# Start-up rework: embedding tile layout and loads, PE warm-up matmuls, split constant loading, and build order

A Trainium2 kernel in Tile, reviewed for correctness before it was run.

## The reference

~~~python
import math
import jax, jax.numpy as jnp
from jax import lax
import numpy as np
D_MODEL = 2048
BATCH = 1
SEQ = 256
DEPTH = 2
N_META = 16
BLOCK = 128
WINDOW = 128
META_PAD = BLOCK - N_META
HEAD_DIM = 64
N_Q_HEADS = 16
N_KV_HEADS = 4
Q_PER_KV = N_Q_HEADS // N_KV_HEADS
ATTN_WIDTH = N_Q_HEADS * HEAD_DIM
KV_WIDTH = N_KV_HEADS * HEAD_DIM
SSM_WIDTH = D_MODEL // 2
SSM_GROUP = 16
SSM_GROUPS = SSM_WIDTH // SSM_GROUP
SSM_STATE = 64
DT_MIN = 1e-3
DT_MAX = 1e-1
D_FF = 4 * D_MODEL
N_BUCKETS = 32
MAX_DISTANCE = 128
DN_ALPHA = (2 * DEPTH) ** 0.25
DN_BETA = (8 * DEPTH) ** -0.25
LN_EPS = 1e-5
NEG_INF = -1e30
IN_WIDTH = ATTN_WIDTH + 2 * KV_WIDTH + SSM_WIDTH + 2 * D_MODEL
SPLITS = [ATTN_WIDTH, ATTN_WIDTH + KV_WIDTH, ATTN_WIDTH + 2 * KV_WIDTH,
          ATTN_WIDTH + 2 * KV_WIDTH + SSM_WIDTH]
kernel_name = 'hybrid_s5_swa_gated_deepnorm'
def layer_norm(x, g, b):
    xf = x.astype(jnp.float32)
    mu = jnp.mean(xf, axis=-1, keepdims=True)
    xc = xf - mu
    var = jnp.mean(xc * xc, axis=-1, keepdims=True)
    y = xc * lax.rsqrt(var + LN_EPS) * g.astype(jnp.float32) + b.astype(jnp.float32)
    return y.astype(x.dtype)
def t5_bucket(dist):
    n = jnp.maximum(dist, 0)
    max_exact = N_BUCKETS // 2
    nf = jnp.maximum(n, 1).astype(jnp.float32)
    large = max_exact + (jnp.log(nf / max_exact) / math.log(MAX_DISTANCE / max_exact)
                         * (N_BUCKETS - max_exact)).astype(jnp.int32)
    large = jnp.minimum(large, N_BUCKETS - 1)
    return jnp.where(n < max_exact, n, large)
def band_layout(n_blocks):
    blk = jnp.arange(n_blocks, dtype=jnp.int32)[:, None]
    j = jnp.arange(BLOCK, dtype=jnp.int32)[None, :]
    q_pos = blk * BLOCK + j
    k_meta = jnp.broadcast_to(j, (n_blocks, BLOCK))
    k_prev = (blk - 1) * BLOCK + j
    k_pos = jnp.concatenate([k_meta, k_prev, q_pos], axis=1)
    dist = q_pos[:, :, None] - k_pos[:, None, :]
    kp = k_pos[:, None, :]
    is_meta_seg = (jnp.arange(3 * BLOCK) < BLOCK)[None, None, :]
    meta_ok = kp >= META_PAD
    real_ok = (kp >= BLOCK) & (dist < WINDOW)
    valid = (dist >= 0) & jnp.where(is_meta_seg, meta_ok, real_ok)
    return dist, valid
def sliding_window_attention(q, k, v, attn_bias, sinks):
    b, lp, _ = q.shape
    nb = lp // BLOCK
    q = q.reshape(b, nb, BLOCK, N_KV_HEADS, Q_PER_KV, HEAD_DIM)
    def bands(t):
        t = t.reshape(b, nb, BLOCK, N_KV_HEADS, HEAD_DIM)
        meta = jnp.broadcast_to(t[:, :1], t.shape)
        prev = jnp.pad(t[:, :-1], ((0, 0), (1, 0), (0, 0), (0, 0), (0, 0)))
        return jnp.concatenate([meta, prev, t], axis=2)
    kb, vb = bands(k), bands(v)
    s = jnp.einsum('bnqkgd,bnskd->bnkgqs', q, kb).astype(jnp.float32) * (HEAD_DIM ** -0.5) + attn_bias
    sink = sinks.astype(jnp.float32).reshape(1, 1, N_KV_HEADS, Q_PER_KV, 1, 1)
    m = jnp.maximum(jnp.max(s, axis=-1, keepdims=True), sink)
    p = jnp.exp(s - m)
    p = p / (jnp.sum(p, axis=-1, keepdims=True) + jnp.exp(sink - m))
    o = jnp.einsum('bnkgqs,bnskd->bnqkgd', p.astype(vb.dtype), vb)
    return o.reshape(b, lp, ATTN_WIDTH)
def s5_mixer(u, lam_re, lam_im, log_step, b_re, b_im, c_re, c_im, d_skip, w_glu):
    bsz, L, _ = u.shape
    uf = u.astype(jnp.float32).reshape(bsz, L, SSM_GROUPS, SSM_GROUP)
    lr, li = lam_re.astype(jnp.float32), lam_im.astype(jnp.float32)
    dt = jnp.exp(log_step.astype(jnp.float32))[:, None]
    decay = jnp.exp(lr * dt)
    ar, ai = decay * jnp.cos(li * dt), decay * jnp.sin(li * dt)
    den = lr * lr + li * li
    nr, ni = ar - 1.0, ai
    zr = (nr * lr + ni * li) / den
    zi = (ni * lr - nr * li) / den
    br_, bi_ = b_re.astype(jnp.float32), b_im.astype(jnp.float32)
    bbar_re = zr[..., None] * br_ - zi[..., None] * bi_
    bbar_im = zr[..., None] * bi_ + zi[..., None] * br_
    xr = jnp.einsum('blgp,gnp->blgn', uf, bbar_re)
    xi = jnp.einsum('blgp,gnp->blgn', uf, bbar_im)
    a_r = jnp.broadcast_to(ar, (1, L) + ar.shape)
    a_i = jnp.broadcast_to(ai, (1, L) + ai.shape)
    def combine(e1, e2):
        a1r, a1i, b1r, b1i = e1
        a2r, a2i, b2r, b2i = e2
        return (a1r * a2r - a1i * a2i,
                a1r * a2i + a1i * a2r,
                a2r * b1r - a2i * b1i + b2r,
                a2r * b1i + a2i * b1r + b2i)
    _, _, hr, hi = lax.associative_scan(combine, (a_r, a_i, xr, xi), axis=1)
    y = (jnp.einsum('blgn,gpn->blgp', hr, c_re.astype(jnp.float32))
         - jnp.einsum('blgn,gpn->blgp', hi, c_im.astype(jnp.float32))
         + d_skip.astype(jnp.float32) * uf)
    y = jax.nn.gelu(y.reshape(bsz, L, SSM_WIDTH))
    y = y * jax.nn.sigmoid(y @ w_glu.astype(jnp.float32))
    return y.astype(u.dtype)
def hybrid_layer(h, attn_bias, in_proj, gate_b, sinks, lam_re, lam_im, log_step, b_re, b_im,
                 c_re, c_im, d_skip, w_glu, w_attn_up, w_ssm_up, w_out, ln_mix_g, ln_mix_b,
                 w_mlp_up, w_mlp_down, ln_mlp_g, ln_mlp_b):
    z = h @ in_proj
    q, k, v, u, g = jnp.split(z, SPLITS, axis=-1)
    gates = jax.nn.sigmoid((g + gate_b).astype(jnp.float32)).astype(h.dtype)
    g_attn, g_ssm = jnp.split(gates, 2, axis=-1)
    pad = ((0, 0), (META_PAD, 0), (0, 0))
    y_attn = sliding_window_attention(jnp.pad(q, pad), jnp.pad(k, pad), jnp.pad(v, pad),
                                      attn_bias, sinks)[:, META_PAD:]
    y_ssm = s5_mixer(u, lam_re, lam_im, log_step, b_re, b_im, c_re, c_im, d_skip, w_glu)
    mixed = (g_attn * (y_attn @ w_attn_up) + g_ssm * (y_ssm @ w_ssm_up)) @ w_out
    h = layer_norm(DN_ALPHA * h + mixed, ln_mix_g, ln_mix_b)
    f = jnp.square(jax.nn.relu(h @ w_mlp_up)) @ w_mlp_down
    return layer_norm(DN_ALPHA * h + f, ln_mlp_g, ln_mlp_b)
def setup_inputs(seed: int = 0) -> dict:
    key = jax.random.key(seed)
    ks = jax.random.split(key, 32)
    f32 = jnp.float32
    def nrm(k, shape, scale):
        return jax.random.normal(k, shape, f32) * scale
    G, N, P = SSM_GROUPS, SSM_STATE, SSM_GROUP
    n_idx = jnp.arange(N, dtype=f32)
    return {
        'x': nrm(ks[0], (BATCH, SEQ, D_MODEL), 1.0),
        'meta_tokens': nrm(ks[1], (N_META, D_MODEL), 1.0),
        'ln_emb_g': 1.0 + nrm(ks[2], (D_MODEL,), 0.02),
        'ln_emb_b': nrm(ks[3], (D_MODEL,), 0.02),
        'rel_bias': nrm(ks[4], (N_BUCKETS, N_Q_HEADS), 0.5),
        'in_proj': nrm(ks[5], (DEPTH, D_MODEL, IN_WIDTH), D_MODEL ** -0.5),
        'gate_b': nrm(ks[6], (DEPTH, 2 * D_MODEL), 0.02),
        'attn_sinks': nrm(ks[7], (DEPTH, N_Q_HEADS), 0.5),
        'ssm_lambda_re': -0.5 + nrm(ks[8], (DEPTH, G, N), 0.01),
        'ssm_lambda_im': math.pi * n_idx + nrm(ks[9], (DEPTH, G, N), 0.01),
        'ssm_log_step': jax.random.uniform(ks[10], (DEPTH, G), f32, math.log(DT_MIN), math.log(DT_MAX)),
        'ssm_b_re': nrm(ks[11], (DEPTH, G, N, P), (2 * P) ** -0.5),
        'ssm_b_im': nrm(ks[12], (DEPTH, G, N, P), (2 * P) ** -0.5),
        'ssm_c_re': nrm(ks[13], (DEPTH, G, P, N), 0.5 ** 0.5),
        'ssm_c_im': nrm(ks[14], (DEPTH, G, P, N), 0.5 ** 0.5),
        'ssm_d': nrm(ks[15], (DEPTH, G, P), 0.5),
        'ssm_w_glu': nrm(ks[16], (DEPTH, SSM_WIDTH, SSM_WIDTH), SSM_WIDTH ** -0.5),
        'w_attn_up': nrm(ks[17], (DEPTH, ATTN_WIDTH, D_MODEL), ATTN_WIDTH ** -0.5),
        'w_ssm_up': nrm(ks[18], (DEPTH, SSM_WIDTH, D_MODEL), SSM_WIDTH ** -0.5),
        'w_out': nrm(ks[19], (DEPTH, D_MODEL, D_MODEL), DN_BETA * D_MODEL ** -0.5),
        'ln_mix_g': 1.0 + nrm(ks[20], (DEPTH, D_MODEL), 0.02),
        'ln_mix_b': nrm(ks[21], (DEPTH, D_MODEL), 0.02),
        'w_mlp_up': nrm(ks[22], (DEPTH, D_MODEL, D_FF), D_MODEL ** -0.5),
        'w_mlp_down': nrm(ks[23], (DEPTH, D_FF, D_MODEL), DN_BETA * D_FF ** -0.5),
        'ln_mlp_g': 1.0 + nrm(ks[24], (DEPTH, D_MODEL), 0.02),
        'ln_mlp_b': nrm(ks[25], (DEPTH, D_MODEL), 0.02),
    }
def reference(x, meta_tokens, ln_emb_g, ln_emb_b, rel_bias, in_proj, gate_b, attn_sinks,
              ssm_lambda_re, ssm_lambda_im, ssm_log_step, ssm_b_re, ssm_b_im, ssm_c_re, ssm_c_im,
              ssm_d, ssm_w_glu, w_attn_up, w_ssm_up, w_out, ln_mix_g, ln_mix_b,
              w_mlp_up, w_mlp_down, ln_mlp_g, ln_mlp_b):
    bsz, seq, _ = x.shape
    meta = jnp.broadcast_to(meta_tokens[None].astype(x.dtype), (bsz, N_META, D_MODEL))
    h = layer_norm(jnp.concatenate([meta, x], axis=1), ln_emb_g, ln_emb_b)
    n_blocks = (seq + BLOCK) // BLOCK
    dist, valid = band_layout(n_blocks)
    bias = rel_bias.astype(jnp.float32)[t5_bucket(dist)]
    bias = bias.transpose(0, 3, 1, 2).reshape(n_blocks, N_KV_HEADS, Q_PER_KV, BLOCK, 3 * BLOCK)
    attn_bias = jnp.where(valid[:, None, None], bias, NEG_INF)
    for l in range(DEPTH):
        h = hybrid_layer(h, attn_bias, in_proj[l], gate_b[l], attn_sinks[l],
                         ssm_lambda_re[l], ssm_lambda_im[l], ssm_log_step[l],
                         ssm_b_re[l], ssm_b_im[l], ssm_c_re[l], ssm_c_im[l], ssm_d[l],
                         ssm_w_glu[l], w_attn_up[l], w_ssm_up[l], w_out[l],
                         ln_mix_g[l], ln_mix_b[l], w_mlp_up[l], w_mlp_down[l],
                         ln_mlp_g[l], ln_mlp_b[l])
    return h[:, N_META:]
_drawn_inputs = setup_inputs
def setup_inputs(seed=0):
    import zlib
    import numpy as np
    out = dict(_drawn_inputs(seed))
    spreads = {}
    factors = {'ln_emb_b': 2.702,
     'gate_b': 64.0,
     'attn_sinks': 38.423,
     'ssm_lambda_re': 200.0,
     'ssm_w_glu': 4.421,
     'rel_bias': 2.725,
     'ssm_lambda_im': 24.88,
     'ssm_log_step': 27.232,
     'ssm_b_re': 33.992,
     'ssm_b_im': 34.384,
     'ssm_c_re': 34.264,
     'ssm_c_im': 34.624}
    for name, (base, spread) in spreads.items():
        noise = np.random.default_rng([zlib.crc32(name.encode()), seed]).standard_normal(out[name].shape)
        drawn = base * np.exp(spread * noise) if base else spread * noise
        out[name] = __import__('jax').numpy.asarray(drawn.astype(out[name].dtype))
    for name, factor in factors.items():
        out[name] = (out[name] * factor).astype(out[name].dtype)
    return out
~~~

## The kernel before

This version passed the check below.

Parts that the change does not touch are left out, as marked.

~~~python
import math
from contextlib import ExitStack
import numpy as np
import concourse.bass as bass
import concourse.tile as tile
from concourse import mybir
from concourse._compat import with_exitstack
F32 = mybir.dt.float32
F32R = mybir.dt.float32r
I32 = mybir.dt.int32
AF = mybir.ActivationFunctionType
ALU = mybir.AluOpType
AX = mybir.AxisListType
D = 2048
SEQ = 256
DEPTH = 2
N_META = 16
NT = SEQ + N_META
KT = D // 128
N_HEADS = 16
ATTN_W = 1024
SSM_W = 1024
FF = 8192
IN_W = ATTN_W + 512 + SSM_W + 2 * D
C_Q, C_K, C_V, C_U, C_GA, C_GS = 0, 1024, 1280, 1536, 2560, 4608
NA = NT // 2
ALPHA = (2 * DEPTH) ** 0.25
EPS = 1e-5
NEG = -1e30
MAGIC = 12582912.0
NR = 384
NM = 272
NCH = FF // 2 // 128
# ... lines 34 to 46 left out
W = "the next step"
def count(ap):
    n = 1
    for d in ap.shape[1:]:
        n *= d
    return n
class Line:
    LAG = {"pe": 200.0, "act": 130.0, "dve": 130.0, "pool": 130.0, "dma": 2000.0}
    OWN = {"pe": 0.0, "act": 130.0, "dve": 130.0, "pool": 0.0, "dma": 0.0}
    def __init__(self):
        self.free = dict(dict.fromkeys(self.LAG, 0.0), dma=0.0)
        self.slots, self.of = {}, {}
        self.last, self.who = 0.0, "dma"
    def place(self, ap, slot):
        self.of[ap.tensor.name] = self.slots.setdefault(slot, [0.0, "dma", 0.0, "dma"])
    def seen(self, t, who, key):
        return t + self.OWN[who] if who == key else t + self.LAG[who] + (100.0 if key == "pe" else 0.0)
    def written(self, ap, key):
        r = self.of[ap.tensor.name]
        return self.seen(r[0], r[1], key)
    def issue(self, key, args, kw, took):
        ins, outs, start = [], [], self.free[key]
        for i, x in [(i, x) for i, x in enumerate(args)] + list(kw.items()):
# ... lines 70 to 85 left out
class Metered:
    FAST = ("tensor_scalar", "tensor_copy", "tensor_scalar_mul", "tensor_scalar_add", "tensor_scalar_sub", "memset")
    def __init__(self, eng, key, line):
        self.eng, self.key, self.line = eng, key, line
    def __getattr__(self, name):
# ... lines 91 to 114 left out
class Slots:
# ... lines 116 to 124 left out
    def take(self, eng, name):
# ... lines 126 to 129 left out
        return ap
    def free(self, ap):
        for i, x in list(self.held.items()):
            if x == ap.tensor.name:
                del self.held[i]
    def __contains__(self, ap):
        return ap.tensor.name in self.held.values()
class Builder:
    LAND, HL = 4, 3
    SLACK, EARLY = 200.0, 100.0
    BANKS, SIDE, TMPS = 6, 3, 6
    FIRST, SPLIT, LATER, TASK = range(4)
    def __init__(self, ctx, tc, a, out):
# ... lines 143 to 149 left out
        mk = lambda n, **k: ctx.enter_context(tc.tile_pool(name=n, **k))
# ... lines 151 to 153 left out
        bank = lambda shape: lambda tag, name: self.ps.tile(shape, F32, name=name, tag=tag, bufs=1)
        self.banks = Slots(self.line, "bank", self.BANKS, bank([128, 512]))
        self.pair = Slots(self.line, "pair", 1, bank([128, 2, 512]))
        self.tmps = Slots(self.line, "tmp", self.TMPS, lambda tag, name: self.sb.tile([128, NT], F32, name=name, tag=tag, bufs=1))
# ... lines 158 to 163 left out
    def t(self, tag, shape, dt=F32, bufs=1):
        self.n += 1
        tag = self.alias.get(tag, tag)
        ap = self.sb.tile(shape, dt, name=f"{tag}_{self.n}", tag=tag, bufs=bufs)
# ... lines 168 to 172 left out
    def get(self, slots, eng):
# ... lines 174 to 176 left out
        return slots.take(eng, self.n)
    def tmp(self):
        return self.get(self.tmps, "act")
    def psum(self, side=False):
        p = self.get(self.banks, "pe")
        if side:
            self.side.add(p.tensor.name)
        return p
    def free(self, ap):
        self.side.discard(ap.tensor.name)
        for x in (self.banks, self.pair, self.tmps):
            x.free(ap)
    def room(self, slots, n=1, eng="pe"):
        if slots is self.banks and len(self.side) + n > self.SIDE:
            return None
# ... lines 192 to 195 left out
    def mm(self, out, lhsT, rhs, start=True, stop=True):
        self.P.matmul(out, lhsT=lhsT, rhs=rhs, start=start, stop=stop)
    def start(self, gen, first=False):
        self.tasks.insert(0 if first else len(self.tasks), gen)
        self.at[gen], self.rank[gen] = ("dve", 0.0), (self.TASK, None)
        return gen
    def own(self, gen, rank=2, bank=None):
        self.front.append(gen)
        self.rank[gen] = rank, bank
# ... lines 205 to 255 left out
    def play(self, lists, ev):
        at, done = [0] * len(lists), [(0.0, "dma")] * len(lists)
        self.dbg = lambda: [(n, at[n], len(x), x[at[n]][1] if at[n] < len(x) else 0) for n, x in enumerate(lists)]
        while True:
            best, left = None, False
            for n, x in enumerate(lists):
                if at[n] < len(x):
                    left = True
                    eng, need, _, _ = x[at[n]]
                    t = max(self.line.seen(*done[n], eng), self.clk[eng]) if eng != "dma" else 0.0
# ... lines 266 to 270 left out
                    else:
                        if best is None or t < best[0]:
                            best = t, n, eng
            if not left:
                return
            if best is None:
# ... lines 277 to 286 left out
    def run(self, steps):
# ... lines 288 to 293 left out
        def split(i):
            a, b = steps[i].cols
            hi, lo = (self.t(x, [128, 1024], F32R, self.HL)[:, :a * b].rearrange("p (a b) -> p a b", a=a) for x in ("wh", "wo"))
            w = land.pop(i)
            t = max(self.line.written(w, "act"), self.line.seen(*self.line.of[hi.tensor.name][2:], "act"))
            yield lambda: ("act", t) if i >= self.HL or (len(self.H) >= i if i else hasattr(self, "normed")) else None
            self.A.copy(hi, w)
            yield self.after("dve")
            self.V.tensor_tensor(out=lo, in0=w, in1=f32(hi), op=ALU.subtract)
# ... lines 303 to 307 left out
        for i in range(self.HL):
            self.own(split(i), self.SPLIT if i else self.FIRST)
        for i, s in enumerate(steps):
            self.step = i
            self.epoch += 1
            if s.pre:
                s.pre()
            while True:
                try:
                    if s.need:
# ... lines 318 to 324 left out
            if i + self.HL < len(steps):
                self.own(split(i + self.HL), self.SPLIT)
            self.pump()
        while self.front:
            self.force()
        yield
    def gemm(self, w, c0, ms, nk, xs, n, evac, wide=2, r0=0, pre=None, join=True):
        steps, ms = [], list(ms)
        both = join and 2 * n == 512
        def joined(m, p, q):
            yield self.after("act")
            t = self.tmp()[:, :n]
            self.A.copy(t, q)
            yield self.after("dve")
            self.V.tensor_tensor(out=p, in0=p, in1=t, op=ALU.add)
            self.free(t)
            yield from evac(m, p)
        for g in range(0, len(ms), wide):
# ... lines 343 to 345 left out
            for k0 in range(0, nk, ku):
                r, c = r0 + 128 * k0, c0 + 128 * group[0]
                src = w[r:r + 128 * ku, c:c + 128 * len(group)].rearrange("(k p) c -> p k c", p=128)
                def need(k0=k0, ku=ku):
                    for k in range(k0, k0 + ku):
                        xs(k)
                def mm(whi, wlo, k0=k0, ku=ku, ps=ps, group=group):
                    self.phase = k0 / nk
                    for j, m in enumerate(group):
                        if k0 == 0:
                            ps[m] = self.psum()
                        p, c = ps[m][:, :n], slice(128 * j, 128 * j + 128)
                        for i in range(ku):
                            k = k0 + i
                            hi, lo = xs(k)
                            if both:
                                two = fr(hi, 0, [[lo.offset - hi.offset, 2], [1, n]])
                                self.mm(ps[m].rearrange("p (a b) -> p a b", a=2), whi[:, i, c], two, k == 0, False)
                            else:
                                self.mm(p, whi[:, i, c], hi, k == 0, False)
                                self.mm(p, whi[:, i, c], lo, False, False)
                            self.mm(p, wlo[:, i, c], hi, False, k == nk - 1)
                        if k == nk - 1:
                            self.own(joined(m, p, ps[m][:, n:2 * n]) if both else evac(m, p), self.FIRST, p)
                steps.append(Step(src, (ku, 128 * len(group)), mm, need, pre if not steps else None))
        return steps
    def constants(self):
        nc, a = self.nc, self.a
        self.onemean = self.t("onemean", [128, 128])
        self.G.memset(self.onemean, 1.0 / D)
        rows, r2 = self.tmp(), self.tmp()
        put = lambda ap, r, src: self.S.dma_start(out=ap[r[0]:r[1], :128], in_=src)
        for i, nme in enumerate(("ln_mlp_g", "ln_mlp_b")):
            put(r2, (32 * i, 32 * i + 32), a[nme].rearrange("l (m c) -> (l m) c", c=128))
        put(r2, (64, 80), a["ln_emb_g"].rearrange("(m c) -> m c", c=128))
        put(r2, (80, 96), a["ln_emb_b"].rearrange("(m c) -> m c", c=128))
        put(r2, (96, 112), a["ssm_d"].rearrange("l (m g) p -> (l m) (g p)", g=8))
        c = self.cols = self.t("cols", [128, 240])
        gb = self.gb = self.t("gbhl", [128, 2, 128], F32R)
        self.gate_b = lambda l, m: c[:, 32 * l + m:32 * l + m + 1]
        self.gcol = lambda which, l, m: 64 + 64 * which + 16 * l + m
        self.emb_g = lambda m: c[:, 192 + m:193 + m]
        self.emb_b = lambda m: c[:, 208 + m:209 + m]
        self.dcol = lambda l, h: c[:, 224 + 8 * l + h:225 + 8 * l + h]
        yield "pe", self.line.written(r2, "pe")
        p = self.psum(True)
        self.P.transpose(p[:, 128:240], r2[:112, :128], self.ident[:112, :112])
        self.A.copy(c[:, 128:240], p[:, 128:240])
        self.free(p)
        self.free(r2)
        put(rows, (0, 64), a["gate_b"].rearrange("l (m c) -> (l m) c", c=128))
        for i, nme in enumerate(("ln_mix_g", "ln_mix_b")):
            put(rows, (64 + 32 * i, 96 + 32 * i), a[nme].rearrange("l (m c) -> (l m) c", c=128))
        self.par_mask = self.t("parmask", [128, 2])
        self.S.dma_start(out=self.par_mask, in_=a["parity"])
        while self.step < 4:
            yield W
        yield "pe", self.line.written(rows, "pe")
        p = self.psum(True)
        self.P.transpose(p[:, 0:128], rows[:, :128], self.ident)
        self.A.activation(out=c[:, 0:64], in_=p[:, 0:64], func=AF.Copy, scale=0.5)
        self.A.copy(c[:, 64:128], p[:, 64:128])
        self.free(p)
        self.free(rows)
        yield self.after("act")
        self.A.copy(gb[:, 0], c[:, 64:192])
        yield self.after("dve")
        self.V.tensor_tensor(out=gb[:, 1], in0=c[:, 64:192], in1=f32(gb[:, 0]), op=ALU.subtract)
    def bias_vectors(self):
        nc, a = self.nc, self.a
        self.swap = self.t("swap", [128, 128])
        self.S.dma_start(out=self.swap, in_=a["swap"])
        ohf = [self.dbl(i).rearrange("p a b -> p (a b)") for i in (30, 31)]
        self.S.dma_start(out=ohf[0][:33, :NR], in_=a["onehot"][:, :NR])
        self.S.dma_start(out=ohf[1][:33, :NM], in_=a["onehot"][:, NR:])
        rb = self.t("rb", [128, 16])
        self.V.memset(rb[32:33, :16], NEG)
        self.S.dma_start(out=rb[:32, :16], in_=a["rel_bias"])
        sk = a["attn_sinks"]
        self.negsink = self.t("negsink", [128, 32])
        self.S.dma_start(out=self.negsink, in_=bass.AP(sk.tensor, sk.offset, [[0, 128], [1, 32]]))
        self.negsink_m = self.t("negsinkm", [128, 4])
        for i in range(4):
            self.S.dma_start(out=self.negsink_m[32 * i:32 * i + 32], in_=bass.AP(sk.tensor, sk.offset + 4 * i, [[0, 32], [1, 4]]))
        while self.step < 4:
            yield W
        self.V.tensor_scalar_mul(self.negsink, self.negsink, -1.0)
        self.V.tensor_scalar_mul(self.negsink_m, self.negsink_m, -1.0)
        yield self.when(self.pair, "pe")
        p = self.get(self.pair, "pe")
        p0, p1 = p[:, 0], p[:, 1]
        self.mm(p0[:16, :NR], rb[:33, :16], ohf[0][:33, :NR])
        self.mm(p1[:16, :NM], rb[:33, :16], ohf[1][:33, :NM])
        yield self.after("act")
        f, f2 = self.t("D29", [128, 2 * NT]), self.t("D28", [128, 2 * NT])
        self.A.copy(f[:16, :NR], p0[:16, :NR])
        self.A.copy(f2[:16, :NM], p1[:16, :NM])
        self.free(p)
        self.fr_d = self.dr.tile([16, NR], F32, name="fr_d")
        self.fm_d = self.dr.tile([16, NM], F32, name="fm_d")
        self.S.dma_start(out=self.fr_d, in_=f[:16, :NR])
        self.S.dma_start(out=self.fm_d, in_=f2[:16, :NM])
    def s5_load(self):
        a = self.a
        box = [self.dbl(i) for i in range(16, 20)]
        self.cells = iter([b.rearrange("p a b -> p (a b)")[:64, 128 * j:128 * j + 128] for b in box for j in range(4)])
        self.lr, self.li = next(self.cells), next(self.cells)
        self.dt = self.t("zdt", [64, 2])
        self.tb = [self.t(f"tb{i}", [128, 512]) for i in range(2)]
        self.k0 = [self.t(f"k0{i}", [128, 128]) for i in range(2)]
        self.vm = self.t("vm", [128, 4, 256])
        self.lt = [self.t(f"lt{i}", [128, 4, 32]) for i in range(2)]
        for x in self.tb + self.k0 + self.lt + [self.vm]:
            self.G.memset(x, 0.0)
    def s5_fetch(self):
        a = self.a
        self.S.dma_start(out=self.lr, in_=a["ssm_lambda_re"].rearrange("l (s g) n -> (l s) (g n)", g=2))
        self.S.dma_start(out=self.li, in_=a["ssm_lambda_im"].rearrange("l (s g) n -> (l s) (g n)", g=2))
        self.S.dma_start(out=self.dt, in_=a["ssm_log_step"].rearrange("l (s g) -> (l s) g", g=2))
    def exp_op(self, x, k, p, si):
        V = self.V
        si = si.bitcast(I32)
        hi = 0.693145751953125
        lo = math.log(2.0) - hi
        for f in (lambda: V.tensor_scalar(out=x, in0=x, scalar1=-87.0, scalar2=88.0, op0=ALU.max, op1=ALU.min),
                  lambda: V.tensor_scalar(out=k, in0=x, scalar1=1.0 / math.log(2.0), scalar2=MAGIC, op0=ALU.mult, op1=ALU.add),
                  lambda: V.tensor_scalar_sub(k, k, MAGIC),
                  lambda: V.scalar_tensor_tensor(out=x, in0=k, scalar=-hi, in1=x, op0=ALU.mult, op1=ALU.add),
                  lambda: V.scalar_tensor_tensor(out=x, in0=k, scalar=-lo, in1=x, op0=ALU.mult, op1=ALU.add),
                  lambda: V.tensor_scalar_mul(p, x, 1.0 / 5040),
                  *(lambda c=c: V.scalar_tensor_tensor(out=p, in0=p, scalar=c, in1=x, op0=ALU.add, op1=ALU.mult)
                    for c in (1 / 720, 1 / 120, 1 / 24, 1 / 6, 0.5, 1.0)),
                  lambda: V.tensor_scalar(out=si, in0=k, scalar1=127.0, scalar2=8388608.0, op0=ALU.add, op1=ALU.mult),
                  lambda: V.scalar_tensor_tensor(out=x, in0=p, scalar=1.0, in1=si.bitcast(F32), op0=ALU.add, op1=ALU.mult)):
            f()
            yield self.after("dve")
    def s5_params(self):
        V, lr, li, dt = self.V, self.lr, self.li, self.dt
        th, e0, e1, e2, dec, k, r, r2, S, C, n1, n2 = (next(self.cells) for _ in range(12))
        pbox = [self.dbl(i).rearrange("p a b -> p (a b)") for i in range(20, 23)]
        q = lambda i: pbox[i // 3][:64, 128 * (i % 3):128 * (i % 3) + 128]
# ... lines 487 to 489 left out
        M, P, N = ALU.mult, ALU.add, ALU.subtract
        yield "dve", max(self.line.written(x, "dve") for x in (lr, li, dt))
        yield from self.exp_op(dt, e0[:, :2], e1[:, :2], e2[:, :2])
        dtb = fr(dt, 0, [[1, 2], [0, 64]])
# ... lines 494 to 504 left out
        yield self.after("dve")
        ts(r, r, -0.7854, 0.7854, ALU.max, ALU.min)
        tt(r2, r, r)
        V.tensor_scalar_mul(S, r2, -1.0 / 39916800)
        V.tensor_scalar_mul(C, r2, -1.0 / 3628800)
        for c, d in ((1 / 362880, 1 / 40320), (-1 / 5040, -1 / 720), (1 / 120, 1 / 24), (-1 / 6, -0.5)):
            stt(S, S, c, r2, P, M)
            stt(C, C, d, r2, P, M)
        yield self.after("dve")
        stt(S, S, 1.0, r, P, M)
# ... lines 515 to 522 left out
        yield self.after("dve")
        sn, cs = r, r2
        tt(sn, S, k)
        tt(cs, C, k)
# ... lines 527 to 561 left out
        parf = self.par.rearrange("p a b -> p (a b)")
        t = self.line.written(q(0), "pe")
        yield lambda: ("pe", max(self.room(self.pair), t)) if self.room(self.pair) is not None else None
        p = self.get(self.pair, "pe")
        for i in range(9):
            self.P.transpose(p[:, i // 8, 64 * (i % 8):64 * (i % 8) + 64], q(i), self.ident[:64, :64])
        yield self.after("act")
        self.A.copy(parf[:, :512], p[:, 0, :])
        self.A.copy(parf[:, 512:], p[:, 1, :64])
        self.free(p)
        yield self.after("dve")
        yield from self.seeds(0, self.V)
    def seeds(self, l, E):
        eng = E.key
        sb = self.seed_b = self.t("seedb", [128, 32, 3, 8])
        sa = self.seed_a = self.t("seeda", [128, 32, 2, 17])
# ... lines 578 to 624 left out
        return [mul(0), mul(1), lambda: V.tensor_tensor(out=e[:, jj], in0=w[0], in1=w[1], op=ALU.add)]
    def phase_table(self, l):
        yield from self.seeds(l, self.V)
        self.table = self.dr.tile([16, 128, 4 * NA], F32, name="turns")
        last = None
        def store(r, e):
            self.S.dma_start(out=self.table[r], in_=e.rearrange("p a b c -> p (a b c)"))
        for r in range(16):
            e = self.t("bias", [128, 2, 2, NA], F32, 2)
            for jj in range(2):
                w = [self.t(x, [128, 2, NA]) for x in ("lnn", "lnw")]
                for f in self.turn_terms(r, jj, w, e):
                    yield self.after("dve")
                    f()
            if last:
                store(*last)
            last = r, e
        for _ in range(4):
            yield W
        store(*last)
    def embed_load(self):
        nc, a = self.nc, self.a
        x = a["x"][0]
        self.rows = [(128, [(0, 16, a["meta_tokens"], 0), (16, 112, x, 0)]), (128, [(0, 128, x, 112)]), (16, [(0, 16, x, 240)])]
        self.xt = {}
        for i in (2, 0, 1):
            n, parts = self.rows[i]
            for c in range(4):
                self.xt[i, c] = self.t(f"D{4 * i + c}", [128, 512])
                for p0, pn, src, r0 in parts:
                    self.S.dma_start(out=self.xt[i, c][p0:p0 + pn], in_=src[r0:r0 + pn, 512 * c:512 * c + 512])
    def embed(self):
        V, A, xt, rows = self.V, self.A, self.xt, self.rows
        self.H = {}
        st = self.t("est", [128, 3, 4, 6])
        mv = self.t("emv", [128, 3, 2])
        self.G.memset(mv, 1.0)
        for i in (2, 0, 1):
            n = rows[i][0]
            for c in range(4):
                yield "dve", self.line.written(xt[i, c], "dve")
                V.bn_stats(out=st[:n, i, c, :], in_=xt[i, c][:n])
            V.bn_aggr(out=mv[:n, i, :], in_=st[:n, i].rearrange("p a b -> p (a b)"))
        rs, nm = self.t("ers", [128, 3]), self.t("enm", [128, 3])
        yield from self.rsqrt(rs, fr(mv, 1, [[2, 3]]), [128, 3], "er")
        V.scalar_tensor_tensor(out=nm, in0=fr(mv, 0, [[2, 3]]), scalar=-1.0, in1=rs, op0=ALU.mult, op1=ALU.mult)
        for k in range(KT):
            self.own(self.embed_put(k, mv, rs, nm), self.FIRST)
    def embed_put(self, k, mv, rs, nm):
        V, A, xt, rows = self.V, self.A, self.xt, self.rows
        c = k // 4
        if k % 4 == 0:
            for i in (1, 0, 2):
                n = rows[i][0]
                x = xt[i, c][:n]
                if i == 1 and c == 0:
                    yield "act", self.line.written(nm, "act")
                    A.activation(out=x, in_=x, func=AF.Identity, scale=rs[:n, i:i + 1], bias=nm[:n, i:i + 1])
                else:
                    yield "dve", self.line.written(rs, "dve")
                    V.tensor_scalar(out=x, in0=x, scalar1=mv[:n, i, 0:1], scalar2=rs[:n, i:i + 1], op0=ALU.subtract, op1=ALU.mult)
            self.normed = c
        room = self.when(self.banks, "pe")
        yield lambda: room() if getattr(self, "normed", -1) >= c else None
        p = self.psum()
        for i, (n, _) in enumerate(rows):
            self.P.transpose(p[:, 128 * i:128 * i + n], xt[i, c][:n, 128 * (k % 4):128 * (k % 4) + 128], self.ident[:n, :n])
        yield self.after("act")
        f = self.tmp()
        A.activation(out=f, in_=p[:, :NT], func=AF.Identity, scale=self.emb_g(k), bias=self.emb_b(k))
        self.free(p)
        h = self.t(f"H{k}", [128, 2, NT + 2], F32R)
        yield from self.hi_lo(h, f, slice(0, NT))
        self.free(f)
        self.H[k] = h
    def hi_lo(self, dst, src, sl, half=False):
        yield self.after("act")
        hi, lo = dst[:, 0, sl], dst[:, 1, sl]
        if half:
            self.A.activation(out=hi, in_=src, func=AF.Copy, scale=0.5)
        else:
            self.A.copy(hi, src)
        yield self.after("dve")
        if half:
            self.V.scalar_tensor_tensor(out=lo, in0=src, scalar=0.5, in1=f32(hi), op0=ALU.mult, op1=ALU.subtract)
        else:
            self.V.tensor_tensor(out=lo, in0=src, in1=f32(hi), op=ALU.subtract)
    def rsqrt(self, out, v, shape, tag):
        V = self.V
# ... lines 714 to 730 left out
    def ln_add(self, m, x):
# ... lines 732 to 734 left out
        if m == 0:
            yield self.after("pe")
            p = self.get(self.pair, "pe")
            self.mm(p[:, 0, :n], self.onemean, x)
            yield self.after("act")
            A.activation(out=s["c"], in_=p[:, 0, :n], func=AF.Copy, scale=float(KT))
            self.free(p)
        if m:
            yield lambda: ("dve", self.line.written(s["c"], "dve")) if "on" in s else None
        else:
            yield self.after("dve")
# ... lines 746 to 756 left out
        A.activation(out=hi, in_=x, func=AF.Copy, scale=g)
        A.copy(xg[:, :, NT:], fr(f32(self.gb), col - 64, [[128, 2], [32, 2]]))
        yield self.after("dve")
        V.scalar_tensor_tensor(out=lo, in0=x, scalar=g, in1=f32(hi), op0=ALU.mult, op1=ALU.subtract)
        s["XG"][m] = xg
        if m:
            yield self.when(self.tmps, "act")
            sq = self.tmp()[:, :n]
        else:
            sq = s["s2"]
# ... lines 767 to 772 left out
        if s["on"] == KT:
            self.own(self.ln_end(s))
    @staticmethod
    def spare(m):
        return f"D{m if m < 8 else m + 8}"
    def ln_end(self, s):
        V, A = self.V, self.A
        n, T0 = s["n"], s["T0"]
        if s["which"]:
            self.alias.update([x for m in range(KT) for x in ((f"H{m}", self.spare(m)), (self.spare(m), f"H{m}"))])
        yield self.after("pe")
        p = self.get(self.pair, "pe")
        self.mm(p[:, 0, :n], self.onemean, s["s1"])
        self.mm(p[:, 1, :n], self.onemean, s["s2"])
        yield self.after("act")
        v, rs = self.tmp()[:, :n], self.t("lnr", [128, NT])[:, :n]
        A.activation(out=v, in_=p[:, 0, :n], func=AF.Square)
        yield self.after("dve")
        V.tensor_tensor(out=v, in0=p[:, 1, :n], in1=v, op=ALU.subtract)
        yield from self.rsqrt(rs, v, [128, n], "ln")
        self.free(v)
        nm = s["c"]
        V.scalar_tensor_tensor(out=nm, in0=p[:, 0, :n], scalar=-1.0, in1=rs, op0=ALU.mult, op1=ALU.mult)
        self.free(p)
        s["rs"], s["nm"] = rs, nm
        for k in range(KT):
            self.own(self.ln_put(s, k))
    def ln_put(self, s, k):
        V, A = self.V, self.A
        x, col = s["xs"][k], self.gcol(s["which"], s["l"], k)
        g, b = self.cols[:, col:col + 1], self.cols[:, col + 32:col + 33]
        yield lambda: ("act", self.room(self.tmps, 1, "act")) if self.room(self.tmps, 3, "act") is not None else None
        u = self.tmp()[:, :s["n"]]
        A.activation(out=u, in_=s["nm"], func=AF.Identity, scale=g, bias=b)
        yield "dve", self.line.written(s["rs"], "dve")
# ... lines 808 to 837 left out
    def attention(self, l, last):
        V, A = self.V, self.A
        V_, P_, A_ = "dve", "pe", "act"
# ... lines 841 to 1032 left out
    def s5(self, l, last):
# ... lines 1034 to 1038 left out
        U = lambda h: self.U[h][:, 0, :].rearrange("p (b a) -> p b a", b=2)
        X = lambda h: self.U[h][:, 1, :].rearrange("p (q a) -> p q a", q=2)
        ev, st = {}, {h: {} for h in range(8)}
        sx, vx = (lambda: self.room(self.banks)), (lambda: self.room(self.pair))
        U_ = lambda h: lambda: self.UT.get(h)
        V_, P_, A_ = "dve", "pe", "act"
# ... lines 1045 to 1050 left out
        def prep_b(h):
            s = st[h]
            w = {}
            def mul(i, z, ri):
# ... lines 1055 to 1058 left out
                return f
            def put(g2, ri, x, y, op):
                def f():
                    r = slice(64 * g2, 64 * g2 + 64)
# ... lines 1063 to 1080 left out
        def prep_c(h):
# ... lines 1082 to 1096 left out
            def mul(i, z):
# ... lines 1098 to 1100 left out
                return f
            def put(ri, op):
                def f():
                    if ri == 0:
# ... lines 1105 to 1237 left out
    def layer(self, l, prev):
# ... lines 1239 to 1316 left out
        YS, MX, XS, HID = {}, {}, {}, {}
# ... lines 1318 to 1413 left out
    def s5_task(self, l, last):
        while getattr(self, "seeded", -1) < l or 3 not in self.U:
            yield W
        yield from self.s5(l, last)
    def residual_tok(self, XS, s, ctx):
        R = ctx["res"] = {}
        while s.get("done", 0) < KT:
            yield W
        for c in range(4):
            for t in range(2):
                while t == 0 and (self.room(self.banks, 2) is None or self.phase > 0.5):
                    yield W
                yield self.after("pe")
                p = ctx["rp", t] = self.psum(True)
                for j in range(4):
                    x = XS[2 * c + j // 2][:, j % 2, 128 * t:128 * t + 128]
                    self.P.transpose(p[:, 128 * j:128 * j + 128], x, self.ident)
            for t in range(2):
                yield self.after("act")
# ... lines 1433 to 1436 left out
    def down_tok(self, w, l, c, hid, ctx):
        V = self.V
        steps = []
        def pre():
            if c == 0:
                self.three_halves = self.t("enm", [128, 3])[:, 0:1]
                self.G.memset(self.three_halves, 1.5)
                self.drain(ctx["rt"])
                ctx["st"] = self.t("fst", [128, 2, 4, 6])
            else:
                self.load_final(l)
        for cc in range(4):
            state = {}
            for u in range(NCH // 2):
                r = 4096 * c + 256 * u
                src = w[r:r + 256, 512 * cc:512 * cc + 512].rearrange("(k p) c -> p k c", p=128)
                def need(u=u):
                    for j in range(2):
                        hid(2 * u + j)
                def mm(whi, wlo, u=u, cc=cc, state=state):
                    if u == 0:
                        state["p"], state["late"] = [self.psum() for _ in range(2)], []
                    end = u == NCH // 2 - 1
                    todo = [(t, u, whi, wlo) for t in range(2)]
                    if c == 1 and cc == 3 and u >= NCH // 2 - 3:
                        state["late"].append(todo.pop())
                        todo += state["late"] if end else []
                    for n, (t, v, whi, wlo) in enumerate(todo):
                        p = state["p"][t]
                        for j in range(2):
# ... lines 1467 to 1470 left out
                        if v == NCH // 2 - 1:
                            self.own(add(t, cc, p), self.FIRST, p)
                def add(t, cc, p):
                    yield self.after("dve")
# ... lines 1475 to 1477 left out
                    if c == 1:
                        yield self.after("dve")
                        V.bn_stats(out=ctx["st"][:, t, cc, :], in_=x)
                        if cc == 3:
                            yield from self.final_norm(t, ctx)
                steps.append(Step(src, (2, 512), mm, need, pre if cc == 0 and u == 0 else None))
        return steps
    def load_final(self, l):
        a = self.a
        self.fg, self.fb = {}, {}
        for c in range(4):
            for d, n, t in ((self.fg, "ln_mlp_g", 2 * c), (self.fb, "ln_mlp_b", 2 * c + 1)):
                d[c] = self.t(f"H{t}", [128, 512])
                self.S.dma_start(out=d[c], in_=bass.AP(a[n].tensor, a[n].offset + l * D + 512 * c, [[0, 128], [1, 512]]))
    def final_norm(self, t, ctx):
        V, A = self.V, self.A
        mv, rs, nv, w, other = (self.t(f"{n}{t}", [128, w]) for n, w in (("fmv", 2), ("frs", 1), ("fnv", 1), ("fnw", 1), ("fro", 1)))
        yield self.after("dve")
        V.bn_aggr(out=mv, in_=ctx["st"][:, t].rearrange("p a b -> p (a b)"))
        yield self.after("dve")
        V.tensor_scalar(out=w, in0=mv[:, 1:2], scalar1=EPS, scalar2=None, op0=ALU.add)
        yield self.after("dve")
        V.tensor_scalar(out=nv, in0=w, scalar1=-0.5, scalar2=None, op0=ALU.mult)
        V.tensor_scalar(out=rs.bitcast(I32), in0=w.bitcast(I32), scalar1=-0.5, scalar2=float(0x5F3759DF), op0=ALU.mult, op1=ALU.add)
        state = {"rs": rs}
        def root():
            for i in range(3):
                r = state["rs"]
                yield self.after("act")
                A.activation(out=w, in_=r, func=AF.Square)
                yield self.after("act")
                A.activation(out=w, in_=w, func=AF.Identity, scale=nv, bias=self.three_halves)
                yield self.after("act")
                state["rs"] = rs if i % 2 else other
                A.activation(out=state["rs"], in_=w, func=AF.Copy, scale=r)
            state["done"] = self.line.last
        def centred(c):
            yield self.after("dve")
            x = ctx["res"][c, t]
            V.scalar_tensor_tensor(out=x, in0=x, scalar=mv[:, 0:1], in1=self.fg[c], op0=ALU.subtract, op1=ALU.mult)
            yield lambda: ("dve", self.line.written(state["rs"], "dve")) if "done" in state else None
            V.scalar_tensor_tensor(out=x, in0=x, scalar=state["rs"], in1=self.fb[c], op0=ALU.mult, op1=ALU.add)
            self.S.dma_start(out=self.out[0, 128 * t:128 * t + 128, 512 * c:512 * c + 512], in_=x)
        self.own(root(), self.FIRST)
        for c in range(4):
            self.own(centred(c), self.LATER if t else self.TASK)
    def build(self):
        self.ident = self.t("ident", [128, 128])
        self.S.dma_start(out=self.ident, in_=self.a["ident"])
        self.s5_load()
        self.embed_load()
        self.s5_fetch()
        self.start(self.s5_params())
        self.own(self.embed(), self.FIRST)
        self.own(self.constants(), self.FIRST)
        self.start(self.bias_vectors())
        steps = []
        for l in range(DEPTH):
            steps += self.layer(l, l or None)
        run = self.run(steps)
        next(run)
        next(run)
@with_exitstack
def hybrid_trunk(ctx, tc, arrays, out):
    with tc.manual_schedule():
        Builder(ctx, tc, arrays, out).build()
def shape_constants():
    n = np.arange(0, 272, dtype=np.float32)
    large = 16 + (np.log(np.maximum(n, 1) / np.float32(16)) / np.float32(math.log(8.0)) * np.float32(16)).astype(np.int32)
    bucket = np.where(n < 16, n.astype(np.int32), np.minimum(large, 31))
    onehot = np.zeros((33, NR + NM), np.float32)
    for i in range(NR):
        d = i - 127
        onehot[bucket[d] if 0 <= d < 128 else 32, i] = 1.0
    for i in range(NM):
        onehot[bucket[i + 1] if i + 1 < 272 else 32, NR + i] = 1.0
    swap = np.zeros((128, 128), np.float32)
    swap[np.arange(128), (np.arange(128) + 64) % 128] = 1.0
    odd = (np.arange(128) // 16) % 2
    parity = np.stack([1 - odd, odd], 1).astype(np.float32)
    return {"ident": np.eye(128, dtype=np.float32), "swap": swap, "onehot": onehot, "parity": parity}
_INS = ["x", "meta_tokens", "ln_emb_g", "ln_emb_b", "rel_bias", "in_proj", "gate_b", "attn_sinks", "ssm_lambda_re",
        "ssm_lambda_im", "ssm_log_step", "ssm_b_re", "ssm_b_im", "ssm_c_re", "ssm_c_im", "ssm_d", "ssm_w_glu", "w_attn_up",
        "w_ssm_up", "w_out", "ln_mix_g", "ln_mix_b", "w_mlp_up", "w_mlp_down", "ln_mlp_g", "ln_mlp_b"]
def kernel(**inputs):
    import concourse.bacc as bacc
# ... lines 1564 to 1568 left out
    aps = {n[3:]: nc.dram_tensor(n, v.shape, mybir.dt.from_np(v.dtype), kind="ExternalInput").ap() for n, v in arrays.items()}
    out = nc.dram_tensor("out_0", (1, SEQ, D), F32, kind="ExternalOutput").ap()
# ... lines 1571 to 1575 left out
~~~

## The change

The change shortens the time before the first projection. Tokens are loaded as two full 128-row tiles spread over two DMA queues, and the 16 meta tokens go into a small zero-padded third tile. The embedding gain and bias arrive first in a transfer of their own, while the other constants and the S5 loads come after the first weight loads. Throwaway matmuls are issued while the layer-norm statistics are gathered, so that TensorE is already at full clock when the projections begin.

~~~diff
--- before.py
+++ after.py
@@ -370,44 +370,47 @@
                 steps.append(Step(src, (ku, 128 * len(group)), mm, need, pre if not steps else None))
         return steps
     def constants(self):
         nc, a = self.nc, self.a
-        self.onemean = self.t("onemean", [128, 128])
-        self.G.memset(self.onemean, 1.0 / D)
-        rows, r2 = self.tmp(), self.tmp()
-        put = lambda ap, r, src: self.S.dma_start(out=ap[r[0]:r[1], :128], in_=src)
-        for i, nme in enumerate(("ln_mlp_g", "ln_mlp_b")):
-            put(r2, (32 * i, 32 * i + 32), a[nme].rearrange("l (m c) -> (l m) c", c=128))
-        put(r2, (64, 80), a["ln_emb_g"].rearrange("(m c) -> m c", c=128))
-        put(r2, (80, 96), a["ln_emb_b"].rearrange("(m c) -> m c", c=128))
-        put(r2, (96, 112), a["ssm_d"].rearrange("l (m g) p -> (l m) (g p)", g=8))
+        first = self.tmp()
+        put = lambda q, ap, r, src: q.dma_start(out=ap[r[0]:r[1], :128], in_=src)
+        put(self.S2, first, (0, 16), a["ln_emb_g"].rearrange("(m c) -> m c", c=128))
+        put(self.S2, first, (16, 32), a["ln_emb_b"].rearrange("(m c) -> m c", c=128))
         c = self.cols = self.t("cols", [128, 240])
         gb = self.gb = self.t("gbhl", [128, 2, 128], F32R)
         self.gate_b = lambda l, m: c[:, 32 * l + m:32 * l + m + 1]
         self.gcol = lambda which, l, m: 64 + 64 * which + 16 * l + m
         self.emb_g = lambda m: c[:, 192 + m:193 + m]
         self.emb_b = lambda m: c[:, 208 + m:209 + m]
         self.dcol = lambda l, h: c[:, 224 + 8 * l + h:225 + 8 * l + h]
-        yield "pe", self.line.written(r2, "pe")
+        yield
+        yield "pe", self.line.written(first, "pe")
         p = self.psum(True)
-        self.P.transpose(p[:, 128:240], r2[:112, :128], self.ident[:112, :112])
-        self.A.copy(c[:, 128:240], p[:, 128:240])
+        self.P.transpose(p[:, :32], first[:32, :128], self.ident[:32, :32])
+        self.A.copy(c[:, 192:224], p[:, :32])
         self.free(p)
-        self.free(r2)
-        put(rows, (0, 64), a["gate_b"].rearrange("l (m c) -> (l m) c", c=128))
+        self.free(first)
+        rows, r2 = self.tmp(), self.tmp()
+        for i, nme in enumerate(("ln_mlp_g", "ln_mlp_b")):
+            put(self.S, r2, (32 * i, 32 * i + 32), a[nme].rearrange("l (m c) -> (l m) c", c=128))
+        put(self.S, r2, (64, 80), a["ssm_d"].rearrange("l (m g) p -> (l m) (g p)", g=8))
+        put(self.S, rows, (0, 64), a["gate_b"].rearrange("l (m c) -> (l m) c", c=128))
         for i, nme in enumerate(("ln_mix_g", "ln_mix_b")):
-            put(rows, (64 + 32 * i, 96 + 32 * i), a[nme].rearrange("l (m c) -> (l m) c", c=128))
+            put(self.S, rows, (64 + 32 * i, 96 + 32 * i), a[nme].rearrange("l (m c) -> (l m) c", c=128))
         self.par_mask = self.t("parmask", [128, 2])
         self.S.dma_start(out=self.par_mask, in_=a["parity"])
         while self.step < 4:
             yield W
         yield "pe", self.line.written(rows, "pe")
         p = self.psum(True)
         self.P.transpose(p[:, 0:128], rows[:, :128], self.ident)
+        self.P.transpose(p[:, 128:208], r2[:80, :128], self.ident[:80, :80])
         self.A.activation(out=c[:, 0:64], in_=p[:, 0:64], func=AF.Copy, scale=0.5)
-        self.A.copy(c[:, 64:128], p[:, 64:128])
+        self.A.copy(c[:, 64:192], p[:, 64:192])
+        self.A.copy(c[:, 224:240], p[:, 192:208])
         self.free(p)
         self.free(rows)
+        self.free(r2)
         yield self.after("act")
         self.A.copy(gb[:, 0], c[:, 64:192])
         yield self.after("dve")
         self.V.tensor_tensor(out=gb[:, 1], in0=c[:, 64:192], in1=f32(gb[:, 0]), op=ALU.subtract)
@@ -454,12 +457,12 @@
         self.tb = [self.t(f"tb{i}", [128, 512]) for i in range(2)]
         self.k0 = [self.t(f"k0{i}", [128, 128]) for i in range(2)]
         self.vm = self.t("vm", [128, 4, 256])
         self.lt = [self.t(f"lt{i}", [128, 4, 32]) for i in range(2)]
+    def s5_fetch(self):
+        a = self.a
         for x in self.tb + self.k0 + self.lt + [self.vm]:
             self.G.memset(x, 0.0)
-    def s5_fetch(self):
-        a = self.a
         self.S.dma_start(out=self.lr, in_=a["ssm_lambda_re"].rearrange("l (s g) n -> (l s) (g n)", g=2))
         self.S.dma_start(out=self.li, in_=a["ssm_lambda_im"].rearrange("l (s g) n -> (l s) (g n)", g=2))
         self.S.dma_start(out=self.dt, in_=a["ssm_log_step"].rearrange("l (s g) -> (l s) g", g=2))
     def exp_op(self, x, k, p, si):
@@ -642,41 +645,53 @@
         for _ in range(4):
             yield W
         store(*last)
     def embed_load(self):
-        nc, a = self.nc, self.a
-        x = a["x"][0]
-        self.rows = [(128, [(0, 16, a["meta_tokens"], 0), (16, 112, x, 0)]), (128, [(0, 128, x, 112)]), (16, [(0, 16, x, 240)])]
-        self.xt = {}
-        for i in (2, 0, 1):
-            n, parts = self.rows[i]
-            for c in range(4):
-                self.xt[i, c] = self.t(f"D{4 * i + c}", [128, 512])
-                for p0, pn, src, r0 in parts:
-                    self.S.dma_start(out=self.xt[i, c][p0:p0 + pn], in_=src[r0:r0 + pn, 512 * c:512 * c + 512])
+        x = self.a["x"][0]
+        self.onemean = self.t("onemean", [128, 128])
+        self.G.memset(self.onemean, 1.0 / D)
+        self.xt = {(i, c): self.t(f"D{4 * i + c}", [128, 512]) for i in range(3) for c in range(4)}
+        self.tiles = ((128, 16), (128, 144), (16, 0))
+        for c in range(4):
+            self.G.memset(self.xt[2, c], 0.0)
+            self.G.dma_start(out=self.xt[2, c][:16], in_=self.a["meta_tokens"][:, 512 * c:512 * c + 512])
+        for i, c in ((0, 0), (0, 1), (1, 0), (1, 1), (0, 2), (0, 3), (1, 2), (1, 3)):
+            (self.S2 if c == 3 else self.S).dma_start(out=self.xt[i, c], in_=x[128 * i:128 * i + 128, 512 * c:512 * c + 512])
     def embed(self):
-        V, A, xt, rows = self.V, self.A, self.xt, self.rows
+        V, A, xt = self.V, self.A, self.xt
         self.H = {}
         st = self.t("est", [128, 3, 4, 6])
         mv = self.t("emv", [128, 3, 2])
-        self.G.memset(mv, 1.0)
+        V.memset(mv, 1.0)
+        warm = self.psum()
+        left = [(i, c) for c in range(4) for i in (2, 0, 1)]
+        while left:
+            i, c = min(left, key=lambda ic: self.line.written(xt[ic], "dve"))
+            left.remove((i, c))
+            n = self.tiles[i][0]
+            yield "dve", self.line.written(xt[i, c], "dve")
+            V.bn_stats(out=st[:n, i, c, :], in_=xt[i, c][:n])
+            if i < 2:
+                for _ in range(3):
+                    self.mm(warm[:, :128], self.onemean, xt[i, c][:, :128])
         for i in (2, 0, 1):
-            n = rows[i][0]
-            for c in range(4):
-                yield "dve", self.line.written(xt[i, c], "dve")
-                V.bn_stats(out=st[:n, i, c, :], in_=xt[i, c][:n])
+            n = self.tiles[i][0]
             V.bn_aggr(out=mv[:n, i, :], in_=st[:n, i].rearrange("p a b -> p (a b)"))
         rs, nm = self.t("ers", [128, 3]), self.t("enm", [128, 3])
-        yield from self.rsqrt(rs, fr(mv, 1, [[2, 3]]), [128, 3], "er")
+        for _ in self.rsqrt(rs, fr(mv, 1, [[2, 3]]), [128, 3], "er"):
+            pass
+        for _ in range(4):
+            self.mm(warm[:, :72], self.onemean, st.rearrange("p a b c -> p (a b c)"))
+        self.free(warm)
         V.scalar_tensor_tensor(out=nm, in0=fr(mv, 0, [[2, 3]]), scalar=-1.0, in1=rs, op0=ALU.mult, op1=ALU.mult)
         for k in range(KT):
             self.own(self.embed_put(k, mv, rs, nm), self.FIRST)
     def embed_put(self, k, mv, rs, nm):
-        V, A, xt, rows = self.V, self.A, self.xt, self.rows
+        V, A, xt = self.V, self.A, self.xt
         c = k // 4
         if k % 4 == 0:
             for i in (1, 0, 2):
-                n = rows[i][0]
+                n = self.tiles[i][0]
                 x = xt[i, c][:n]
                 if i == 1 and c == 0:
                     yield "act", self.line.written(nm, "act")
                     A.activation(out=x, in_=x, func=AF.Identity, scale=rs[:n, i:i + 1], bias=nm[:n, i:i + 1])
@@ -686,10 +701,13 @@
             self.normed = c
         room = self.when(self.banks, "pe")
         yield lambda: room() if getattr(self, "normed", -1) >= c else None
         p = self.psum()
-        for i, (n, _) in enumerate(rows):
-            self.P.transpose(p[:, 128 * i:128 * i + n], xt[i, c][:n, 128 * (k % 4):128 * (k % 4) + 128], self.ident[:n, :n])
+        f = slice(128 * (k % 4), 128 * (k % 4) + 128)
+        for i in range(2):
+            o = self.tiles[i][1]
+            self.P.transpose(p[:, o:o + 128], xt[i, c][:, f], self.ident)
+        self.mm(p[:, :16], xt[2, c][:, f], self.ident[:, :16])
         yield self.after("act")
         f = self.tmp()
         A.activation(out=f, in_=p[:, :NT], func=AF.Identity, scale=self.emb_g(k), bias=self.emb_b(k))
         self.free(p)
@@ -1523,20 +1541,22 @@
             self.own(centred(c), self.LATER if t else self.TASK)
     def build(self):
         self.ident = self.t("ident", [128, 128])
         self.S.dma_start(out=self.ident, in_=self.a["ident"])
+        consts = self.constants()
+        self.embed_load()
+        next(consts)
         self.s5_load()
-        self.embed_load()
-        self.s5_fetch()
-        self.start(self.s5_params())
-        self.own(self.embed(), self.FIRST)
-        self.own(self.constants(), self.FIRST)
-        self.start(self.bias_vectors())
         steps = []
         for l in range(DEPTH):
             steps += self.layer(l, l or None)
         run = self.run(steps)
         next(run)
+        self.s5_fetch()
+        self.own(self.embed(), self.FIRST)
+        self.own(consts, self.FIRST)
+        self.start(self.s5_params())
+        self.start(self.bias_vectors())
         next(run)
 @with_exitstack
 def hybrid_trunk(ctx, tc, arrays, out):
     with tc.manual_schedule():
~~~

## The check

The check is the build for the chip, then a run in the instruction-level simulator with its race detector on. The run must end, and the outputs must be finite and agree with the reference within bounds. The ways it can end:

A. it passes
B. a data race: two accesses to the same memory (SBUF, PSUM or DRAM) that nothing orders, a PSUM bank conflict among them
C. a semaphore race: a wait that different increments can meet, or an increment or clear that is not ordered with a wait and can change what the wait sees
D. deadlock or hang: instructions wait on each other for ever, whether the build finds the cycle, the simulator stops, or the run times out
E. NaN or inf turns up in an output or on the way
F. wrong values: finite, but they differ from the reference by more than the check allows
G. a read of memory that was never written or still holds another tile's data, or an access out of bounds
H. the build refuses the kernel: no space, an operand or instruction that the hardware rules do not allow, or a check of the builder such as low-precision accumulation
I. the chip stops the program with an error

## The review, before the run

**Token layout.** `self.tiles = ((128, 16), (128, 144), (16, 0))` puts x[0:128] in columns 16–143, x[128:256] in 144–271 and meta in 0–15. This is the old order, and `p[:, :NT]` is fully written. The three writes share one bank, but none accumulates, so each `start` flag clears only bits. Safe.

**Meta tile.** `self.mm(p[:, :16], xt[2, c][:, f], self.ident[:, :16])` contracts over 128 partitions although only 16 hold data. `self.G.memset(self.xt[2, c], 0.0)` covers the other 112. In-place normalisation touches only `[:n]`, so zeros remain. The memset and the DMA overlap on one tile and Tile orders them. Safe.

**Constants.**
- `first` rows 0–15 and 16–31 become columns 192–223, matching `emb_g` and `emb_b`.
- `r2[:80]` gives p[:, 128:208]: MLP gain 128–159, MLP bias 160–191, `ssm_d` 192–207.
- The copies to 64:192 and 224:240 match `gcol` and `dcol`.
- All 80 rows of `r2` and all 128 rows of `rows` are loaded.
- Two of six tmps are now held until step 4. Four remain for `embed_put`, which takes one at a time, so no slot deadlock appears.
- The gain columns depend on two small DMAs issued before the other loads of `constants`, well before any `embed_put` activation.

**Build order.** `next(consts)` stops at the bare `yield`, and `own(consts)` resumes there. `self.H` is now created after `layer()` and the first `next(run)`. The visible uses of it are inside lambdas or in task bodies that run after it is created. The memsets in `s5_fetch` still precede `s5_params`. `S2` is not defined in the shown text but the change does not add it, so it should already exist.

**Warm bank.** `warm = self.psum()` is written only by PE and never read. Its next owner begins with `start=True`. The later in-place writes to `xt` are write-after-read against these matmuls, and Tile tracks that. The loop's matmuls use only tiles with `i < 2`, which are loaded on all 128 partitions. `onemean` is memset in full.

**Statistics tile.** This is the place that deserves the least trust:

`self.mm(warm[:, :72], self.onemean, st.rearrange("p a b c -> p (a b c)"))`

It reads all 128 partitions of all 72 columns of `st` ([128, 3, 4, 6]). The only writer is `V.bn_stats(out=st[:n, i, c, :], ...)`, with n = 128 for i = 0 and 1, and n = 16 for i = 2. So `st[16:128, 2]`, which is 112 partitions × 24 fp32 in columns 48–71, has no writer.

`V.memset(mv, 1.0)` covers `mv`, not `st`. `st` is the first tile of tag `est`, so no earlier data is there either. Before the change `st` was read only as `st[:n, i]` by `bn_aggr`, so the gap did no harm. Now four matmuls stream it.

The simulator's fill for unwritten memory is NaN. 1/2048 × NaN summed over the partitions makes `warm[:, 48:72]` NaN in every row. Nothing reads `warm`, so the final values would survive. The run therefore passes only if the simulator tolerates such a read in a discarded result. The existing memset of `mv`, whose rows 16–127 for the short tile feed only unused `rs` and `nm` rows, suggests that such reads are not tolerated.

**Numerics.** Running `rsqrt` to exhaustion changes only the interleaving. An fp32 matmul against identity columns adds zeros to one product. No concern.

Chances: A 21%, B 2%, C 1%, D 4%, E 26%, F 2%, G 40%, H 4%, I 0%.

Forecast: G

## The result

The version read memory that it had not written, or went out of bounds.

~~~text
RuntimeError: Attempt to read data for sbuf tensor est_34_132 (id: 39) accessed memory that's partially uninitialized
~~~

## Why

**The fault.** The statistics tile is allocated as `st = self.t("est", [128, 3, 4, 6])`. For each chunk `c` of each token tile `i`, `V.bn_stats(out=st[:n, i, c, :], in_=xt[i, c][:n])` writes six values per partition into it, with `n = self.tiles[i][0]`.

From `self.tiles = ((128, 16), (128, 144), (16, 0))`, `n` is 128 for tiles 0 and 1, and 16 for tile 2, the meta tokens. Each `i` owns 4 × 6 = 24 columns. Columns 0–47 are therefore written on all 128 partitions. Columns 48–71 are written on partitions 0–15 only, which leaves 112 × 24 = 2688 fp32 elements without a writer.

The change then adds four throwaway matmuls with `st` as the moving operand:

`self.mm(warm[:, :72], self.onemean, st.rearrange("p a b c -> p (a b c)"))`

`self.onemean` has 128 partitions, so each matmul contracts over all 128 rows and takes all 72 columns. Each one covers the written rows and the 2688 unwritten elements together. That fits the message, which names a tensor `est_34_132` and calls the accessed memory "partially uninitialized". The allocator names a tile `f"{tag}_{self.n}"`, so the prefix is the tag `est`.

**Why the version before passed.** The short tile had 16 rows there as well, and `st` had the same gap. The visible reader was `V.bn_aggr(out=mv[:n, i, :], in_=st[:n, i].rearrange("p a b -> p (a b)"))`, which is cut to the same `n` as the writer. The gap was present but never read. The change did not create the hole; it added the first reader that covers it.

**How the code handles other short operands.** `mv` has the same shape of gap, and `rsqrt` is given all 128 rows of it, so `V.memset(mv, 1.0)` fills it first. The third token tile is used as a 128-row operand in `embed_put`, so `self.G.memset(self.xt[2, c], 0.0)` fills it first. No such line exists for `st`.

**Repair (not run).** Add `V.memset(st, 0.0)` next to `V.memset(mv, 1.0)`, before the loop. The memset and the `bn_stats` writes are on VectorE and overlap in memory, so Tile orders them, and every element of `st` is written before PE reads it.

An alternative, also not run, is to read only the full tiles: `st[:, :2]` into `warm[:, :48]`. `bn_aggr` already consumed all 24 columns of those tiles in the passing version, so `bn_stats` does fill them. Either form removes the read of unwritten memory and does not merely quiet the check.

**Unrelated lines.** The warm-up matmuls inside the loop read `xt[i, c][:, :128]` for `i < 2` only, and these tiles are loaded on all partitions. The new constants split, the load order and the meta-token matmul do not touch `est`.

**Not settled.** The message names the tensor and no instruction. That a matmul is the reader follows from its being the only visible access wider than the writes. Nothing shows whether the rest of the changed version would pass once this read is gone.

## On a chip

From the code shown, the fault would probably do no harm on a chip: the matmuls would sum whatever bytes lie in those rows into `warm`, which nothing reads before `self.free(warm)`. Visible users that write a bank through `mm` do so first with `start` true, by its default or by `k == 0` in `gemm`, and, by the Trainium skill's page "PSUM — Partial Sum Buffer", such a matmul overwrites its output; the fp32 transposes, whose flags the code does not show, and users of the bank in lines left out were not checked.

## The review in hindsight

The review named the cause and the right letter. The deciding step was to set the extent of the new read, all 128 partitions and 72 columns, against each write extent `st[:n, i, c, :]`, and to count what remained: "112 partitions × 24 fp32 in columns 48–71, has no writer". It also saw that the old reader was limited by the same `n`, which explains why the earlier version passed.

One weakness is real. After tracing the NaN into `warm[:, 48:72]`, it left open whether the simulator tolerates such a read in a discarded result, and leaned on the memset of `mv` as a hint. That memset is weak evidence about the checker, since it could equally keep NaN out of `rsqrt`. The tool's message shows that the read itself is refused, whether or not its result is used.

## What to carry to other kernels

When a change adds a reader of an existing tile, even one whose result is thrown away, compare its full extent in partitions and columns with the union of the writes that come before it. A tile filled through `[:n]` slices with a ragged last piece has a hole unless something else fills it, and a reader that is not cut to the same `n` can reach into it. The check refuses the read itself, so a dummy matmul needs operands as fully written as a real one.
